# A change to a kernel

A Trainium2 kernel in Tile. Each change is traced through the code before it is run; then its result is given, and at the end why.

## The inputs

From the reference program:

~~~python
D_MODEL = 1024
BATCH = 1
SEQ = 256
DEPTH = 2
N_MEM = 256
HEAD_DIM = 64
MIX_WIDTH = 3 * D_MODEL // 4
MIX_HEADS = MIX_WIDTH // HEAD_DIM
MEM_HEADS = 4
MEM_WIDTH = MEM_HEADS * HEAD_DIM
NSA_KV_GROUPS = 4
NSA_GROUP_SIZE = MIX_HEADS // NSA_KV_GROUPS
KV_WIDTH = NSA_KV_GROUPS * HEAD_DIM
CMP_BLOCK = 32
CMP_STRIDE = 16
CMP_HIDDEN = 2 * HEAD_DIM
SEL_BLOCK = 64
SEL_TOPN = 16
WINDOW = 512
NSA_Q_BLOCK = 64
FORCE_SCORE = 1.0e4
NSA_IN = MIX_WIDTH + 6 * KV_WIDTH + 3 * MIX_HEADS + MEM_WIDTH
DECAY_LORA = 64
ICLR_LORA = 64
GATE_LORA = 160
RW_SHIFT = 3 * MIX_WIDTH + DECAY_LORA + ICLR_LORA + GATE_LORA
RW_IN = RW_SHIFT + MEM_WIDTH
GN_EPS = 64e-5
FFN_HIDDEN = -(-8 * D_MODEL // (3 * 256)) * 256
N_NSA = (DEPTH + 1) // 2
N_RWKV = DEPTH // 2
RMS_EPS = 1e-6
NEG_INF = -1e30
DEPTH_2 = 1
CHUNK = 128
N_SGU_GROUPS = 8
SGU_WIDTH = D_MODEL
SGU_GROUP_DIM = SGU_WIDTH // N_SGU_GROUPS
N_HEADS = 8
HEAD_DIM_2 = 128
ATTN_WIDTH = N_HEADS * HEAD_DIM_2
Q_BLOCK = 128
def setup_inputs(seed=0):
    out = dict(first_inputs(seed))
    for name, value in second_inputs(seed + 1).items():
        if name != "x":
            out[name + "_2"] = value
    return out
def setup_inputs(seed=0):
    import zlib
    import numpy as np
    out = dict(_drawn_inputs(seed))
    spreads = {}
    factors = {'norm_mem': 7.099,
     'rw_w2': 50.981,
     'rw_k_k': 24.576,
     'rw_lnx_b': 14.573,
     'nsa_gate_b': 3.416,
     'rw_a2': 3.084,
     'rw_k_a': 6.412,
     'rw_lnx_w': 7.101}
    for name, (base, spread) in spreads.items():
        noise = np.random.default_rng([zlib.crc32(name.encode()), seed]).standard_normal(out[name].shape)
        drawn = base * np.exp(spread * noise) if base else spread * noise
        out[name] = __import__('jax').numpy.asarray(drawn.astype(out[name].dtype))
    for name, factor in factors.items():
        out[name] = (out[name] * factor).astype(out[name].dtype)
    return out
~~~

## The kernel

This version passes the check below. Parts that the changes do not touch are left out, as marked.

~~~python
import math
from contextlib import ExitStack
import numpy as np
import concourse.bass as bass
import concourse.tile as tile
from concourse import mybir
from concourse._compat import with_exitstack
F32 = mybir.dt.float32
F32R = mybir.dt.float32r
AF = mybir.ActivationFunctionType
ALU = mybir.AluOpType
AX = mybir.AxisListType
I32 = mybir.dt.int32
P = 128
D = 1024
NC = D // P
S = 256
FFN = 2816
NJ = FFN // 256
MIX = 768
NP = MIX // P
RW_SHIFT = 3 * MIX + 64 + 64 + 160
NCMP = 15
PMAX = 1024
BIG = 1.0e30
DECAY = -math.exp(-0.5)
PC = {}
# ... lines 28 to 37 left out
NPC = _at
def _alibi(n):
    def pow2(m):
        start = 2.0 ** (-8.0 / m)
        return [start ** (i + 1) for i in range(m)]
    c = 2 ** int(math.floor(math.log2(n)))
    s = pow2(c)
    if c < n:
        s = s + pow2(2 * c)[0::2][: n - c]
    return np.asarray(s, dtype=np.float32)
HEADS = [3 * (2 * (p // 3) + par) + p % 3 for p in range(NP) for par in range(2)]
SLOPES = [float(v) for v in _alibi(12)[HEADS]]
def _row_blocks(k, w):
    return np.array_split(np.arange(k), -(-k // min(4, PMAX // w)))
@with_exitstack
def tile_kernel(ctx: ExitStack, tc: tile.TileContext, I, out, taps=None, upto=99):
    nc = tc.nc
    PS = bass.MemoryType.PSUM
    const = ctx.enter_context(tc.tile_pool(name="const", bufs=1))
    wpool = ctx.enter_context(tc.tile_pool(name="wpool", bufs=1))
    xpool = ctx.enter_context(tc.tile_pool(name="xpool", bufs=1))
    work = ctx.enter_context(tc.tile_pool(name="work", bufs=1))
    def pool(stack, name, side="left", space=None):
        kw = {} if space is None else {"space": space}
        return stack.enter_context(tc.tile_pool(name=name, bufs=1, side=side, reuse_waits="tile", **kw))
    def tap(name, ap):
        if taps is not None and name in taps:
            nc.gpsimd.dma_start(out=taps[name], in_=ap)
    pjs = ExitStack()
    pjp = {}
    def pj_banks(n):
        pjs.close()
        pjp.update(pool=pool(pjs, "pj", space=PS), n=n)
    def pj(name="pj"):
        return pjp["pool"].tile([P, 512], F32, tag="pj", name=name, bufs=pjp["n"])
    def f32(ap):
        return ap.bitcast(F32)
    def cload(name, shape, eng=None):
        t = const.tile(shape, F32, tag=name, name=name)
        (eng or nc.gpsimd).dma_start(out=t, in_=I[name])
        return t
    xT = xpool.tile([P, NC, S], F32, tag="xT", name="xT")
    for i in range(4):
        nc.scalar.dma_start(out=xT[:, 2 * i:2 * i + 2, :], in_=I["xT"][:, 2 * i:2 * i + 2, :])
    pch = cload("pch", [P, NPC])
    eye0 = work.tile([P, P], F32, tag="sq", name="eye0")
    nc.gpsimd.dma_start(out=eye0, in_=I["ident"])
    eye_r = const.tile([P, P], F32R, tag="eye_r", name="eye_r")
    nc.vector.tensor_copy(out=eye_r, in_=eye0)
    ident = f32(eye_r)
    ones = const.tile([P, P], F32, tag="ones", name="ones")
    nc.vector.memset(ones, 1.0)
    eps = const.tile([P, 1], F32, tag="eps", name="eps")
    nc.vector.memset(eps, 1e-6)
    def pc(name, c, n=P):
        return pch[:n, PC[name] + c:PC[name] + c + 1]
    class Stream:
        def __init__(self, name):
            self.ap = I[name]
            self.off = 0
        def piece(self, kk, w):
            subs = []
            for rows in _row_blocks(kk, w):
                n = len(rows) * w
                st = wpool.tile([P, PMAX], F32, tag="wst", name="wst", bufs=3)
                nc.sync.dma_start(
                    out=st[:, :n],
                    in_=self.ap[self.off:self.off + P * n].rearrange("(p f) -> p f", p=P),
                )
                self.off += P * n
                hi = wpool.tile([P, PMAX], F32R, tag="whi", name="whi", bufs=3)
                lo = wpool.tile([P, PMAX], F32R, tag="wlo", name="wlo", bufs=2)
                nc.scalar.copy(hi[:, :n], st[:, :n])
                nc.vector.tensor_tensor(out=lo[:, :n], in0=st[:, :n], in1=f32(hi[:, :n]), op=ALU.subtract)
                subs += [(hi, lo, r * w) for r in range(len(rows))]
            def part(k, c=slice(None)):
                hi, lo, o = subs[k]
                return hi[:, o:o + w][:, c], lo[:, o:o + w][:, c]
            return part
    def mm3(o, ah, al, bh, bl, start, stop):
        nc.tensor.matmul(o, lhsT=ah, rhs=bh, start=start, stop=False, skip_group_check=True)
        nc.tensor.matmul(o, lhsT=ah, rhs=bl, start=False, stop=False, skip_group_check=True)
        nc.tensor.matmul(o, lhsT=al, rhs=bh, start=False, stop=stop, skip_group_check=True)
    def proj_ch(x, piece, ps, nb=2, kk=NC):
        xh, xl = x
        for k in range(kk):
            for b in range(nb):
                wh, wl = piece(k, slice(b * P, (b + 1) * P))
                mm3(ps[:, b * S:(b + 1) * S], wh, wl, xh[:, k, :], xl[:, k, :],
                    k == 0 and b == 0, k == kk - 1 and b == nb - 1)
    def proj_tok(x, piece, pss, w, kk=NC):
        xh, xl = x
        one = pss[0] is pss[1]
        for k in range(kk):
            wh, wl = piece(k)
            for t in range(2):
                ts = slice(t * P, (t + 1) * P)
                o = pss[t][:, t * w:(t + 1) * w] if one else pss[t][:, :w]
                mm3(o, xh[:, k, ts], xl[:, k, ts], wh, wl,
                    k == 0 and (t == 0 or not one), k == kk - 1 and (t == 1 or not one))
    def transpose_to(dst, src):
        nc.tensor.transpose(dst, src, ident)
    def split_into(h, l, src, scale=None):
        if scale is None:
            nc.scalar.copy(h, src)
            nc.vector.tensor_tensor(out=l, in0=src, in1=f32(h), op=ALU.subtract)
        else:
            nc.scalar.activation(h, src, AF.Copy, scale=scale)
            nc.vector.scalar_tensor_tensor(out=l, in0=src, scalar=scale, in1=f32(h), op0=ALU.mult, op1=ALU.subtract)
    class Operand:
        def __init__(self, xp, name, gain, sq_gain=None):
            self.pool = xp
            self.h = xp.tile([P, NC, S], F32R, tag=name + "h", name=name + "h")
            self.l = xp.tile([P, NC, S], F32R, tag=name + "l", name=name + "l")
            self.name, self.gain, self.sq_gain = name, gain, sq_gain
            self.acc = work.tile([P, 2, S], F32, tag="acc", name=name + "acc")
            self.acc2 = work.tile([P, 2, S], F32, tag="acc2", name=name + "acc2") if sq_gain else None
        def pair(self, i, x):
            for c in (2 * i, 2 * i + 1):
                split_into(self.h[:, c, :], self.l[:, c, :], x[:, c, :], self.gain(c))
            add_squares(self.acc, i, x[:, 2 * i:2 * i + 2, :])
            if self.sq_gain:
                add_squares(self.acc2, i, x[:, 2 * i:2 * i + 2, :], lambda b: self.sq_gain(2 * i + b))
    def add_squares(acc, i, v, scale=None):
        sq = acc if i == 0 else work.tile([P, 2, S], F32, tag="sq", name="sq")
        if scale is None:
            nc.scalar.activation(sq, v, AF.Square)
        else:
            for b in range(2):
                nc.scalar.activation(sq[:, b, :], v[:, b, :], AF.Square, scale=scale(b))
        if i:
            nc.vector.tensor_tensor(out=acc, in0=acc, in1=sq, op=ALU.add)
    def small_rsqrt(v, n, name):
        r = xpool.tile([P, n], F32, tag=name, name=name)
        u = work.tile([P, n], F32, tag=f"{name}u", name=name + "u")
        h = work.tile([P, n], F32, tag=f"{name}h", name=name + "h")
# ... lines 174 to 186 left out
        return r
    def rstd(acc, name, tok=False, acc2=None, tag="rb", bank=pj):
        return rstd_spread(*rstd_token(acc, name, acc2, bank), name, tok, tag, bank)
    def rstd_token(acc, name, acc2=None, bank=pj):
        n = 4 if acc2 else 2
        ps = bank("ps_rt")
# ... lines 193 to 196 left out
        v = work.tile([P, n], F32, tag=name + "v", name=name + "v")
        nc.vector.tensor_scalar(out=v[:, 0:2], in0=ps[:, 0:2], scalar1=1.0 / D, scalar2=1e-6, op0=ALU.mult, op1=ALU.add)
        if acc2:
            q = work.tile([P, 2], F32, tag=name + "q", name=name + "q")
# ... lines 201 to 204 left out
        rep = work.tile([P, 4, P], F32, tag="sq", name=name + "rep")[:, :n, :]
        nc.vector.tensor_copy(out=rep, in_=rt.rearrange("p (t o) -> p t o", o=1).to_broadcast([P, n, P]))
        return rt, rep
    def rstd_spread(rt, rep, name, tok=False, tag="rb", bank=pj):
        n = rep.shape[1]
        ps = bank("ps_rb")
        for t in range(n):
            nc.tensor.transpose(ps[:, t * P:(t + 1) * P], rep[:, t, :], ident)
        out = []
        for i in range(n // 2):
            r = xpool.tile([P, 1, S], F32, tag=tag, name=f"{name}b{i}", bufs=2)
            nc.scalar.copy(r[:, 0, :], ps[:, i * S:(i + 1) * S])
            out.append((r, rt[:, 2 * i:2 * i + 2]) if tok else r)
        return out if n > 2 else out[0]
    def evac_ch(dst, ps, rb, nb=2, scale=None):
        src = ps[:, :nb * S].rearrange("p (b s) -> p b s", b=nb)
        rbb = rb.to_broadcast([P, nb, S])
        if scale is None:
            nc.vector.tensor_tensor(out=dst, in0=src, in1=rbb, op=ALU.mult)
        else:
            nc.vector.scalar_tensor_tensor(out=dst, in0=src, scalar=scale, in1=rbb,
                                           op0=ALU.mult, op1=ALU.mult)
    def out_proj(x, y, kk, s, op):
        for i in range(4):
            ps = pj()
            proj_ch(y, s.piece(kk, 256), ps, kk=kk)
            v = x[:, 2 * i:2 * i + 2, :]
            nc.vector.tensor_tensor(out=v, in0=ps.rearrange("p (b s) -> p b s", b=2), in1=v, op=ALU.add)
            if op is not None:
                op.pair(i, x)
    class PostNorm:
        def __init__(self, name, half):
            self.sums = xpool.tile([P, 2, 2], F32, tag=name + "s", name=name + "s")
            self.name, self.half = name, half
        def run(self, y, kk, s):
            for f in range(2):
                pss = [pj(), pj()]
                proj_tok(y, s.piece(kk, 512), pss, 512, kk)
                for t in range(2):
                    sq = work.tile([P, 512], F32, tag="sq", name="sq")
                    nc.scalar.activation(sq, pss[t], AF.Square, accum_out=self.sums[:, f, t:t + 1])
                    self.half(f, t, pss[t])
                if f == 0:
                    v = work.tile([P, 2], F32, tag="pnv", name="pnv")
# ... lines 249 to 253 left out
    def out_proj_norm(wk, x, y, kk, s, gname, op):
        ps = {}
        r = PostNorm("pn0", lambda f, t, p: ps.update({(f, t): p})).run(y, kk, s)
        yo = wk.tile([P, 2, D], F32, tag="yo", name="yo")
# ... lines 258 to 274 left out
    def final_proj_norm(wk, x, y, kk, s, gain, dst):
        g = wk.tile([P, D], F32, tag="gain", name="gain")
        nc.gpsimd.dma_start(out=g, in_=gain.partition_broadcast(P))
        xt = wk.tile([P, 2, D], F32, tag="xt", name="xt")
# ... lines 279 to 284 left out
        yo = wk.tile([P, 2, D], F32, tag="yo", name="yo")
        def half(f, t, ps):
            fs = slice(f * 512, (f + 1) * 512)
            nc.vector.tensor_tensor(out=yo[:, t, fs], in0=ps, in1=g[:, fs], op=ALU.mult)
# ... lines 289 to 299 left out
    def ffn_in(fp, op, name, s_in):
        hh = fp.tile([P, 2 * NJ, S], F32R, tag="ffh", name="ffh")
        hl = fp.tile([P, 2 * NJ, S], F32R, tag="ffl", name="ffl")
        x = (op.h, op.l)
        ps = {}
        def project(n):
            ps[n] = pj()
            proj_ch(x, s_in.piece(NC, 256), ps[n])
        ps[0], ps[1] = pj(), pj()
        piece = s_in.piece(NC, 512)
# ... lines 310 to 315 left out
        for j in range(NJ):
# ... lines 317 to 319 left out
            if j == 0:
                r = rstd_token(op.acc, name)
                project(2)
                rb = rstd_spread(*r, name)
            gps, ups = ps[2 * j], ps[2 * j + 1]
            g = fp.tile([P, 2, S], F32, tag="ffg", name="ffg", bufs=2)
            evac_ch(g, gps, rb)
            nc.scalar.activation(g, g, AF.Silu)
            u = fp.tile([P, 2, S], F32, tag="ffu", name="ffu", bufs=2)
            evac_ch(u, ups, rb)
            (nc.vector if j == NJ - 1 else nc.gpsimd).tensor_tensor(out=u, in0=u, in1=g, op=ALU.mult)
            js = slice(2 * j, 2 * j + 2)
            split_into(hh[:, js, :], hl[:, js, :], u)
        return hh, hl
    def mem_kv(i, mem, rbm, rtm, wk, kpool):
        s = Stream(f"w_mem_kv_{i}")
        op = (wk.tile([P, NC, S], F32R, tag="mnh", name="mnh"), wk.tile([P, NC, S], F32R, tag="mnl", name="mnl"))
        for c in range(NC):
            split_into(op[0][:, c, :], op[1][:, c, :], mem[:, c, :], pc(f"norm_mem_{i}", c))
        kT = kpool.tile([P, 2, S], F32, tag=f"memk{i}", name=f"memk{i}")
        v = kpool.tile([P, 2, S], F32, tag=f"memv{i}", name=f"memv{i}")
        ps = pj()
        proj_ch(op, s.piece(NC, 256), ps)
        evac_ch(kT, ps, rbm)
        ps = pj()
        proj_tok(op, s.piece(NC, 256), [ps, ps], 256)
        for t in range(2):
            nc.scalar.activation(v[:, t, :], ps[:, t * 256:(t + 1) * 256], AF.Copy, scale=rtm[:, t:t + 1])
        return kT, v
    def cross(wk, bank, qT, kT, v, tags=("xpr", "xpT0", "xpT1")):
        for b in range(2):
            pTs = []
            for par in range(2):
                h0 = 64 * par
                S_ = bank("S")
                for t in range(2):
                    nc.tensor.matmul(S_[:, t * S:(t + 1) * S], lhsT=qT[h0:h0 + 64, b, t * P:(t + 1) * P],
                                     rhs=kT[h0:h0 + 64, b, :], start=True, stop=True)
                nm = wk.tile([P, 2], F32, tag="xnm", name="xnm", bufs=4)
                nc.vector.tensor_reduce(out=nm, in_=S_.rearrange("p (t m) -> p t m", t=2), axis=AX.X,
                                        op=ALU.max, negate=True)
                pr = wk.tile([P, 2, S], F32, tag=tags[0], name="xpr")
                sm = wk.tile([P, 2], F32, tag="xsm", name="xsm", bufs=4)
                for t in range(2):
                    nc.scalar.activation(pr[:, t, :], S_[:, t * S:(t + 1) * S], AF.Exp,
                                         bias=nm[:, t:t + 1], accum_out=sm[:, t:t + 1])
                nc.vector.reciprocal(sm, sm)
                for t in range(2):
                    nc.vector.tensor_scalar_mul(pr[:, t, :], pr[:, t, :], sm[:, t:t + 1])
                tp = bank("tp")
                for mt in range(2):
                    for t in range(2):
                        transpose_to(tp[:, mt * S + t * P:mt * S + (t + 1) * P], pr[:, t, mt * P:(mt + 1) * P])
                pT = wk.tile([P, 2, S], F32, tag=tags[1 + par], name="xpT")
                nc.scalar.copy(pT, tp.rearrange("p (m s) -> p m s", m=2))
                pTs.append(pT)
            O = bank("O")
            for mt in range(2):
                for par in range(2):
                    h0 = 64 * par
                    hd = 2 * b + par
                    nc.tensor.matmul(O[h0:h0 + 64, :S], lhsT=v[:, mt, hd * 64:(hd + 1) * 64],
                                     rhs=pTs[par][:, mt, :], start=(mt == 0), stop=(mt == 1), skip_group_check=True)
            yield b, O
    def banker(pp, sizes):
        tags = {n: (t, b) for t, b, ns in sizes for n in ns}
        def bank(name):
            t, b = tags[name]
            return pp.tile([P, 512], F32, tag=t, name=name, bufs=b)
        return bank
    right = ExitStack()
    def operand(name, gain, sq_gain=None, keep=False):
        if not keep:
            right.close()
        return Operand(pool(right, name, "right"), name, gain, sq_gain)
    pj_banks(3)
    op = operand("hn0", lambda c: pc("norm1_0", c))
    for i in range(4):
        op.pair(i, xT)
    hn = (op.h, op.l)
    s_nsa = Stream("nsa_w_in")
    left = ExitStack()
    yp = pool(left, "y0")
    yh = yp.tile([P, NC, S], F32R, tag="yh", name="yh")
    yl = yp.tile([P, NC, S], F32R, tag="yl", name="yl")
    with ExitStack() as ph:
        ap_ = pool(ph, "nsa")
        bank = banker(pool(ph, "nsap", space=PS), (
            ("s", 2, ("S", "c")), ("t", 2, ("tp",)), ("o", 1, ("O",))))
        def t_(shape, name, dt=F32, bufs=1):
            return ap_.tile(shape, dt, tag=name, name=name, bufs=bufs)
        pcT = t_([P, 3, S], "pcT")
        BL = t_([P, 3, 4, 64], "BL")
# ... lines 413 to 423 left out
        def c_(shape, name, dt=F32, bufs=1):
            return cp_.tile(shape, dt, tag=name, name=name, bufs=bufs)
        w1 = c_([P, 2, 16, P], "cmp_w1")
# ... lines 427 to 440 left out
        nc.gpsimd.dma_start(out=dist, in_=I["dist"])
        tab = t_([P, 12, 384], "tab_a")
        for i, slope in enumerate(SLOPES):
            nc.gpsimd.tensor_scalar(out=tab[:, i, :], in0=dist, scalar1=-slope, scalar2=None, op0=ALU.mult)
        kcT = c_([P, 2, S], "kcT")
        vcT = c_([P, 2, S], "vcT")
        pss = []
        for i in range(2):
            pss.append(pj())
            proj_ch(hn, s_nsa.piece(NC, 256), pss[i])
            nc.sync.dma_start(out=w1[:, i], in_=I["cmp_w1"][:, i])
        rb, rt = rstd(op.acc, "rb0", tok=True, bank=lambda n: bank("O"))
        evac_ch(kcT, pss[0], rb)
        evac_ch(vcT, pss[1], rb)
        hid = c_([P, 2, 4, NCMP], "hid")
        for kv, src in ((0, kcT), (1, vcT)):
            X = c_([P, 5, S], "cmpX")
            nc.gpsimd.memset(X[:, 4, :], 0.0)
            nc.gpsimd.memset(X[64:128, 0:4, S - 1:S], 0.0)
            nc.gpsimd.tensor_copy(
                out=X[:, 4, 0:32].rearrange("p (j two) -> p j two", two=2)[:, :, 0:1],
                in_=posr[:, kv, :].rearrange("p (j o) -> p j o", o=1),
            )
            for g in range(4):
# ... lines 465 to 479 left out
        ps = bank("c")
# ... lines 481 to 503 left out
        pss = [pj(), pj()]
# ... lines 505 to 511 left out
        ps = bank("c")
# ... lines 513 to 542 left out
        at_ = pool(ph, "attn")
        memT = at_.tile([P, NC, S], F32, tag="memT", name="memT")
# ... lines 545 to 549 left out
        ps = pj()
# ... lines 551 to 553 left out
        def attend(p):
            gp = p // 3
            O = bank("O")
            nc.tensor.matmul(O[:, :S], lhsT=BL[:, p // 2, 2 * (p % 2):2 * (p % 2) + 2, :].rearrange("p a d -> p (a d)"),
                             rhs=pcT[:, p // 2, :], start=True, stop=False, skip_group_check=True)
            for br, kT, v in ((0, ksT, vs), (1, kwT, vw)):
                pTs = []
                for par in range(2):
                    hh = 2 * p + par
                    hs = slice(64 * par, 64 * par + 64)
                    nm = at_.tile([P, 2], F32, tag="anm", name="anm", bufs=4)
                    sm = at_.tile([P, 2], F32, tag="asm", name="asm", bufs=4)
                    pr = at_.tile([P, 384], F32, tag="apr", name="apr", bufs=3)
                    S_ = bank("S")
                    nc.tensor.matmul(S_[:, 0:P], lhsT=qT[hs, p, 0:P], rhs=kT[hs, gp, 0:P], start=True, stop=True)
                    nc.tensor.matmul(S_[:, P:384], lhsT=qT[hs, p, P:S], rhs=kT[hs, gp, :], start=True, stop=True)
                    ss = at_.tile([P, 384], F32, tag="ass", name="ass", bufs=3)
                    for t, cs in ((0, slice(0, P)), (1, slice(P, 384))):
                        nc.vector.tensor_tensor_reduce(
                            out=ss[:, cs], in0=S_[:, cs], in1=tab[:, hh, cs], scale=-1.0, scalar=3.0e38,
                            op0=ALU.add, op1=ALU.min, accum_out=nm[:, t:t + 1])
                        nc.scalar.activation(pr[:, cs], ss[:, cs], AF.Exp, scale=-1.0,
                                             bias=nm[:, t:t + 1], accum_out=sm[:, t:t + 1])
                    nc.vector.reciprocal(sm, sm)
                    nc.vector.tensor_tensor(
                        out=sm, in0=sm,
                        in1=gat[:, :, 12:36].rearrange("p t (b h) -> p b t h", b=2)[:, br, :, hh], op=ALU.mult)
                    for t, cs in ((0, slice(0, P)), (1, slice(P, 384))):
                        nc.vector.tensor_scalar_mul(pr[:, cs], pr[:, cs], sm[:, t:t + 1])
                    tp = bank("tp")
                    for i in range(3):
                        transpose_to(tp[:, i * P:(i + 1) * P], pr[:, i * P:(i + 1) * P])
                    pT = at_.tile([P, 384], F32, tag="apT", name="apT", bufs=4)
                    nc.scalar.copy(pT, tp[:, :384])
                    pTs.append(pT)
                for k in range(2):
                    for par in range(2):
                        g = 2 * gp + par
                        hs = slice(64 * par, 64 * par + 64)
                        nc.tensor.matmul(O[hs, k * P:S], lhsT=v[:, k, g * 64:(g + 1) * 64],
                                         rhs=pTs[par][:, k * S:S + k * P],
                                         start=False, stop=(br == 1 and k == 1), skip_group_check=True)
            c = p if p < 4 else p + 2
            split_into(yh[:, c, :], yl[:, c, :], O[:, :S])
        for p in range(4):
            attend(p)
        ps = pj()
        proj_ch(hn, s_nsa.piece(NC, 256), ps)
        evac_ch(qmT, ps, rb, scale=0.125)
        accm = work.tile([P, 2, S], F32, tag="acc2", name="accm")
        for i in range(4):
            add_squares(accm, i, memT[:, 2 * i:2 * i + 2, :])
        rbm, rtm = rstd(accm, "rbm", tok=True)
        memk0, memv0 = mem_kv(0, memT, rbm, rtm, at_, at_)
        for b, O in cross(at_, bank, qmT, memk0, memv0):
            split_into(yh[:, 4 + b, :], yl[:, 4 + b, :], O[:, :S])
        for p in (4, 5):
            attend(p)
        s_wo = Stream("w_o_0")
        out_proj(xT, (yh, yl), 6, s_wo, None)
        memk1, memv1 = mem_kv(1, memT, rbm, rtm, at_, xpool)
    pj_banks(7)
    op = operand("hn1", lambda c: pc("norm2_0", c))
    out_proj(xT, (yh[:, 6:8], yl[:, 6:8]), 2, s_wo, op)
    left.close()
    tap("x_mix0", xT)
    if upto == 0:
        nc.sync.dma_start(out=out, in_=xT)
        left.close()
        right.close()
        pjs.close()
        return
    def ffn(op, i, nxt):
        with ExitStack() as st:
            fp = pool(st, f"ffn{i}")
            hid_ = ffn_in(fp, op, f"rbf{i}", Stream(f"w_ffn_in_{i}"))
            op = nxt() if nxt else None
            out_proj(xT, hid_, 2 * NJ, Stream(f"w_ffn_out_{i}"), op)
        return op
    def loads(name, shapes):
        lp = pool(left, name)
        out = []
        for n, shape in shapes:
            t = lp.tile(shape, F32, tag=n, name=n)
# ... lines 638 to 657 left out
    hn = (op.h, op.l)
    with ExitStack() as ph:
        rp = pool(ph, "rwkv", "right")
        bank = banker(pool(ph, "rwkvp", space=PS), (
            ("e", 2, ("e", "O")), ("i", 2, ("i", "S", "tp")), ("c", 2, ("c",))))
        def t_(shape, name, dt=F32, bufs=1):
            return rp.tile(shape, dt, tag=name, name=name, bufs=bufs)
# ... lines 665 to 671 left out
        VIEW = lambda t: t.rearrange("p b (c s) -> p (b c) s", s=64)
        KR = (slice(0, 64), slice(64, P))
        BR = (slice(64, P), slice(0, 64))
        flat = lambda t: t.rearrange("p b s -> p (b s)")
        quad = lambda ps: ps.rearrange("p (i t) -> p i t", i=4)
        M = t_([P, 8, P], "M")
# ... lines 678 to 681 left out
        rb = rstd(op.acc, "rb2", bank=lambda n: bank("c"))
# ... lines 683 to 687 left out
        def shifted(ps, nb, mu0, name, rows=P, bufs=1):
            z = t_([P, 2, S + 1], "z", bufs=2)
            nc.gpsimd.memset(z[:rows, :nb, 0:1], 0.0)
            nc.vector.tensor_tensor(out=z[:rows, :nb, 1:], in0=ps[:rows, :nb * S].rearrange("p (b s) -> p b s", b=nb),
                                    in1=rb[:rows].to_broadcast([rows, nb, S]), op=ALU.mult)
            d = t_([P, 2, S], "zd")
            nc.gpsimd.tensor_tensor(out=d[:rows, :nb], in0=z[:rows, :nb, 0:S], in1=z[:rows, :nb, 1:], op=ALU.subtract)
            m = t_([P, nb, S], name, bufs=bufs)
            for b in range(nb):
                nc.vector.scalar_tensor_tensor(out=m[:rows, b, :], in0=d[:rows, b, :], scalar=pc("mu", mu0 + b, rows),
                                               in1=z[:rows, b, 1:], op0=ALU.mult, op1=ALU.add)
            return m
# ... lines 700 to 704 left out
        def project():
            out = []
            for _ in range(3):
                ps = pj()
                proj_ch(hn, s_rw.piece(NC, 256), ps)
                out.append(ps)
            return out
        def head_rsqrt(src, name, scale, add, op1, bank_):
            ps = bank_()
            for i in range(4):
# ... lines 715 to 726 left out
        def elementwise(j):
# ... lines 728 to 762 left out
            AR = t_([P, 8, 2, 64], "AR")
            KB = t_([P, 8, 3, 64], "KB")
# ... lines 765 to 776 left out
            def kb(h, n):
                return KB[64 * h:64 * h + 64, n, 1 - h:3 - h, :].rearrange("p a s -> p (a s)")
            SC = t_([P, 8, 2, P], "SC", bufs=2)
# ... lines 780 to 792 left out
            VU = t_([P, 8, 2, 64], "VU", bufs=2)
# ... lines 794 to 829 left out
        def inverse(j, g):
            n0 = 4 * g
            fl = lambda t: t.rearrange("p i t -> p (i t)")
            T, X, E = (t_([P, 4, P], f"{nm}{g}") for nm in ("T", "X", "V"))
            SC, TF = st_[j]["SC"], st_[j]["TF"]
            def mm(lh, rh):
                ps = bank("i")
                for i in range(4):
                    nc.tensor.matmul(ps[:, i * P:(i + 1) * P], lhsT=lh[:, i, :], rhs=rh[:, i, :], start=True, stop=True)
                return ps
            def tr(src):
                ps = bank("i")
                for i in range(4):
                    transpose_to(ps[:, i * P:(i + 1) * P], src[:, i, :])
                return ps
            A_ = M[:, n0:n0 + 4, :]
# ... lines 846 to 855 left out
            X = t_([P, 4, P], f"X{g}")
# ... lines 857 to 861 left out
            for l in range(1, 5):
# ... lines 863 to 865 left out
                X, V = (t_([P, 4, P], f"{nm}{g}") for nm in ("X", "V"))
# ... lines 867 to 874 left out
        def invert(j):
            st_[j]["TF"] = t_([P, 8, P], "TF")
            gens = [inverse(j, 0), inverse(j, 1)]
            while gens:
                for ge in list(gens):
                    if next(ge, StopIteration) is StopIteration:
                        gens.remove(ge)
        def chunks(j):
# ... lines 883 to 885 left out
            for c in range(4):
# ... lines 887 to 933 left out
                if c < 3:
                    St = St2
            cbk = lambda: bank("c")
            ps = cbk()
            nc.tensor.matmul(ps, lhsT=cent, rhs=flat(y), start=True, stop=True)
# ... lines 939 to 943 left out
            nc.vector.tensor_tensor(out=y, in0=y, in1=st_[j]["bv"], op=ALU.add)
            return y
        ys = []
        for j in range(3):
            elementwise(j)
            invert(j)
            ys.append(chunks(j))
        qmT = t_([P, 2, S], "zk")
        ps = pj()
        proj_ch(hn, s_rw.piece(NC, 256), ps)
        evac_ch(qmT, ps, rb, scale=0.125)
        yh = op.pool.tile([P, NC, S], F32R, tag="hn2h", name="yh")
        yl = op.pool.tile([P, NC, S], F32R, tag="hn2l", name="yl")
        for i, j in ((0, 0), (1, 1), (3, 2)):
            split_into(yh[:, 2 * i:2 * i + 2, :], yl[:, 2 * i:2 * i + 2, :], ys[j])
        for b, O in cross(rp, bank, qmT, memk1, memv1, ("cu", "pn", "kn")):
            split_into(yh[:, 4 + b, :], yl[:, 4 + b, :], O[:, :S])
        s_wo = Stream("w_o_1")
        out_proj(xT, (yh, yl), 6, s_wo, None)
    pj_banks(7)
    op = operand("hn3", lambda c: pc("norm2_1", c), keep=True)
# ... lines 965 to 973 left out
    fg = const.tile([P, NC], F32, tag="fg", name="fg")
    nc.vector.tensor_tensor(out=fg, in0=pch[:, PC["final_norm"]:PC["final_norm"] + NC],
                            in1=pch[:, PC["mix_pre_g"]:PC["mix_pre_g"] + NC], op=ALU.mult)
    wsp, bsp, bfr, caus, tri = loads("mxc", (
        ("w_spatial", [P, 8, P]), ("b_spatial", [P, 8, P]), ("b_forget", [P, 8]), ("caus", [P, 384]), ("tri", [P, S])))
# ... lines 979 to 986 left out
    hn = (op.h, op.l)
    pj_banks(3)
    yp = pool(left, "y2")
    yh = yp.tile([P, NC, S], F32R, tag="yh", name="yh")
    yl = yp.tile([P, NC, S], F32R, tag="yl", name="yl")
    with ExitStack() as ph:
        bp = pool(ph, "mix2")
        bank = banker(pool(ph, "mix2p", space=PS), (
            ("s", 2, ("S",)), ("t", 1, ("tp",)), ("o", 1, ("O",)), ("m", 1, ("m",))))
        def t_(shape, name, dt=F32, bufs=1):
            return bp.tile(shape, dt, tag=name, name=name, bufs=bufs)
# ... lines 998 to 1001 left out
        lf = t_([P, 2, 8], "lf")
        lf2 = t_([P, 2, 8], "lf2")
        for j in range(4):
# ... lines 1005 to 1009 left out
            for t in range(2):
                o = 0 if j == 0 else t * 256
                nc.scalar.activation(va[:, t, j * 256:(j + 1) * 256], pss[t][:, o:o + 256], AF.Copy, scale=rt[:, t:t + 1])
                if j == 0:
                    nc.vector.scalar_tensor_tensor(out=lf[:, t, :], in0=pss[t][:, 256:264], scalar=rt[:, t:t + 1],
                                                   in1=bfr, op0=ALU.mult, op1=ALU.add)
        nc.vector.scalar_tensor_tensor(out=lf2, in0=lf, scalar=-1.0, in1=lf, op0=ALU.mult, op1=ALU.min)
        nc.scalar.activation(lf2, lf2, AF.Exp)
        nc.scalar.activation(lf2, lf2, AF.Ln, bias=1.0)
        nc.vector.scalar_tensor_tensor(out=lf, in0=lf, scalar=0.0, in1=lf2, op0=ALU.min, op1=ALU.subtract)
        nlf = t_([P, 2, 8, P], "nlf")
        for t in range(2):
            nc.vector.tensor_scalar(out=nlf[:, t], in0=lf[:, t, :].rearrange("p (h o) -> p h o", o=1).to_broadcast([P, 8, P]),
                                    scalar1=-1.0, scalar2=None, op0=ALU.mult)
        for c in range(NC):
            nc.vector.scalar_tensor_tensor(out=xT[:, c, :], in0=xT[:, c, :], scalar=pc("final_norm", c),
                                           in1=r1[:, 0, :], op0=ALU.mult, op1=ALU.mult)
        yb = t_([P, 8, S], "yb")
        for j in range(4):
            q = t_([P, 2, S], "q2", bufs=2)
            k = t_([P, 2, S], "k2", bufs=2)
            ps = pj()
            proj_ch(hn, s_in.piece(NC, 256), ps)
            evac_ch(q, ps, rb, scale=float(np.float32(P ** -0.5)))
            ps = pj()
            proj_ch(hn, s_in.piece(NC, 256), ps)
            evac_ch(k, ps, rb)
            for b in range(2):
                h = 2 * j + b
                S_ = bank("S")
                nc.tensor.matmul(S_[:, 0:P], lhsT=q[:, b, 0:P], rhs=k[:, b, 0:P], start=True, stop=False)
                nc.tensor.matmul(S_[:, 0:P], lhsT=nlf[:, 0, h, :], rhs=tri[:, 0:P], start=False, stop=True)
                nc.tensor.matmul(S_[:, P:384], lhsT=q[:, b, P:S], rhs=k[:, b, :], start=True, stop=False)
                nc.tensor.matmul(S_[:, P:384], lhsT=nlf[:, 0, h, :], rhs=tri, start=False, stop=False)
                nc.tensor.matmul(S_[:, S:384], lhsT=nlf[:, 1, h, :], rhs=tri[:, 0:P], start=False, stop=True)
                ss = t_([P, 384], "ss", bufs=2)
                pr = t_([P, 384], "pr", bufs=2)
                nm = t_([P, 2], "nm", bufs=4)
                sm = t_([P, 2], "sm", bufs=4)
                for t, cs in ((0, slice(0, P)), (1, slice(P, 384))):
                    nc.vector.tensor_tensor_reduce(
                        out=ss[:, cs], in0=S_[:, cs], in1=caus[:, cs], scale=-1.0, scalar=3.0e38,
                        op0=ALU.add, op1=ALU.min, accum_out=nm[:, t:t + 1])
                    nc.scalar.activation(pr[:, cs], ss[:, cs], AF.Exp, scale=-1.0, bias=nm[:, t:t + 1],
                                         accum_out=sm[:, t:t + 1])
                nc.vector.reciprocal(sm, sm)
# ... lines 1056 to 1062 left out
                O = bank("O")
# ... lines 1064 to 1075 left out
        st = t_([P, 2, 2, 6], "bst")
# ... lines 1077 to 1127 left out
def _f(a):
    return np.ascontiguousarray(np.asarray(a, dtype=np.float32))
def _pieces(w, widths):
    k = w.shape[0] // P
    w = w.reshape(k, P, w.shape[1])
    outs, c = [], 0
    for n in widths:
        for r in _row_blocks(k, n):
            outs.append(w[r, :, c:c + n].transpose(1, 0, 2).reshape(-1))
        c += n
    assert c == w.shape[2]
    return np.concatenate(outs)
def _out(w):
    return _pieces(w, [256] * 4)
def _cols(v, n):
    return np.asarray(v).reshape(n, P).T
# ... lines 1144 to 1159 left out
    s_, t_ = q[:, None] % 64, q[None, :] % 64
    c["scm"] = np.where(q[None, :] < 64, s_ < t_, s_ <= t_).astype(np.float32)
    same = (q[:, None] // 64 == q[None, :] // 64)
# ... lines 1163 to 1172 left out
def layout(i):
    g = lambda n: np.asarray(i[n])
    a = dict(_consts())
    ch = lambda x: x.T.reshape(NC, P, S).transpose(1, 0, 2)
# ... lines 1177 to 1193 left out
    a["cmp_pos"] = g("nsa_cmp_pos")[0].reshape(2, 16, P).transpose(2, 0, 1)
    a["cmp_w1"] = g("nsa_cmp_w1")[0].reshape(2, 16, P, P).transpose(2, 0, 1, 3)
    w2 = g("nsa_cmp_w2")[0]
    a["cmp_w2k"] = np.concatenate([w2[0], w2[0]], axis=1)
# ... lines 1198 to 1200 left out
    for l, mix in enumerate((heads, wo[1][:768])):
        a[f"w_o_{l}"] = np.concatenate([_out(np.concatenate([mix[:512], wo[l][768:]], axis=0)), _out(mix[512:])])
    for l in range(2):
        a[f"w_mem_kv_{l}"] = _pieces(g("w_mem_kv")[l], [256, 256])
        wi = g("w_ffn_in")[l].reshape(D, 2, NJ, 256).transpose(0, 2, 1, 3).reshape(D, 2 * FFN)
        a[f"w_ffn_in_{l}"] = _pieces(wi, [512] + [256] * (2 * NJ - 2))
        a[f"w_ffn_out_{l}"] = _out(g("w_ffn_out")[l])
    w = g("rw_w_in")[0]
    blk = lambda o, j: w[:, o + 256 * j:o + 256 * (j + 1)]
    a["rw_w_in"] = _pieces(
        np.concatenate([w[:, 2304:2432], w[:, 2432:2592]]
                       + [blk(o, j) for j in range(3) for o in (0, 768, 1536)] + [w[:, 2592:]], axis=1),
# ... lines 1213 to 1217 left out
    at = dict(u=0, vs=1024, q=2048, k=3072, va=4096, ga=5120, gb=6144)
# ... lines 1219 to 1233 left out
def kernel(**inputs):
    import concourse.bacc as bacc
    from concourse.bass_utils import run_bass_kernel_spmd
    arrays = layout(inputs)
    nc = bacc.Bacc("TRN2", target_bir_lowering=False, num_devices=1)
    aps = {k: nc.dram_tensor(k, a.shape, F32, kind="ExternalInput").ap() for k, a in arrays.items()}
    o = nc.dram_tensor("out", (P, 2, D), F32, kind="ExternalOutput").ap()
    with tile.TileContext(nc, schedule_with_timeline_sim=True) as tc:
        tile_kernel(tc, aps, o)
    r = run_bass_kernel_spmd(nc, [arrays], core_ids=[0])
    return np.ascontiguousarray(r.results[0]["out"].transpose(1, 0, 2)).reshape(1, S, D)
~~~

## The check

Each version is built for the chip and then run in the instruction-level simulator with its race detector on. The run must end, and the outputs must be finite and agree with the reference within bounds. A version can fail by a data race, a semaphore race, a deadlock, NaN or inf, wrong values, a read of memory that it has not written, or a refusal by the build. The simulator fills memory that was never written with NaN and refuses most reads of bytes that still belong to an earlier tile. Tile gives a tile its slot at its first write; tiles of one tag take their slots in the order in which the code first writes them, while other ready work may be reordered; a deadlock over slots is found when the kernel is built. The race detector takes semaphore waits and drains, with what follows from them, as order. Queue order serves between TensorE's matmuls and transposes, except in the row-tile case below; on another engine it does not order a compute instruction's write after an earlier compute instruction's read, whatever the distance. It also counts as data races, when nothing orders them, two engines on one PSUM bank and 32-partition quadrant, reads included; two matmuls from different row tiles of one tiling mode into one bank and quadrant; and two Pool instructions in which different Q7 cores both read or both write the same 16 partitions, the cores being counted from each operand's start partition. A wait on an engine's compute instruction covers its earlier compute instructions. Most reads of SBUF or PSUM bytes last written under another tensor's name are refused, padding included.

## Change 1, to the kernel above

~~~diff
--- before.py
+++ after.py
@@ -77,9 +77,10 @@
         (eng or nc.gpsimd).dma_start(out=t, in_=I[name])
         return t
     xT = xpool.tile([P, NC, S], F32, tag="xT", name="xT")
-    for i in range(4):
-        nc.scalar.dma_start(out=xT[:, 2 * i:2 * i + 2, :], in_=I["xT"][:, 2 * i:2 * i + 2, :])
-    pch = cload("pch", [P, NPC])
+    def load_x(i):
+        nc.sync.dma_start(out=xT[:, 2 * i:2 * i + 2, :], in_=I["xT"][:, 2 * i:2 * i + 2, :])
+    load_x(0)
+    pch = cload("pch", [P, NPC], nc.scalar)
     eye0 = work.tile([P, P], F32, tag="sq", name="eye0")
     nc.gpsimd.dma_start(out=eye0, in_=I["ident"])
     eye_r = const.tile([P, P], F32R, tag="eye_r", name="eye_r")
@@ -94,7 +95,7 @@
     class Stream:
         def __init__(self, name):
             self.ap = I[name]
-            self.off = 0
+            self.off, self.cut = 0, PMAX
         def piece(self, kk, w):
             subs = []
             for rows in _row_blocks(kk, w):
@@ -107,8 +108,10 @@
                 self.off += P * n
                 hi = wpool.tile([P, PMAX], F32R, tag="whi", name="whi", bufs=3)
                 lo = wpool.tile([P, PMAX], F32R, tag="wlo", name="wlo", bufs=2)
-                nc.scalar.copy(hi[:, :n], st[:, :n])
-                nc.vector.tensor_tensor(out=lo[:, :n], in0=st[:, :n], in1=f32(hi[:, :n]), op=ALU.subtract)
+                for o in range(0, n, self.cut):
+                    c = slice(o, min(n, o + self.cut))
+                    nc.scalar.copy(hi[:, c], st[:, c])
+                    nc.vector.tensor_tensor(out=lo[:, c], in0=st[:, c], in1=f32(hi[:, c]), op=ALU.subtract)
                 subs += [(hi, lo, r * w) for r in range(len(rows))]
             def part(k, c=slice(None)):
                 hi, lo, o = subs[k]
@@ -212,7 +215,7 @@
             nc.tensor.transpose(ps[:, t * P:(t + 1) * P], rep[:, t, :], ident)
         out = []
         for i in range(n // 2):
-            r = xpool.tile([P, 1, S], F32, tag=tag, name=f"{name}b{i}", bufs=2)
+            r = xpool.tile([P, 1, S], F32, tag=tag, name=f"{name}b{i}", bufs=2 if tag == "rb" else 1)
             nc.scalar.copy(r[:, 0, :], ps[:, i * S:(i + 1) * S])
             out.append((r, rt[:, 2 * i:2 * i + 2]) if tok else r)
         return out if n > 2 else out[0]
@@ -331,20 +334,29 @@
             js = slice(2 * j, 2 * j + 2)
             split_into(hh[:, js, :], hl[:, js, :], u)
         return hh, hl
-    def mem_kv(i, mem, rbm, rtm, wk, kpool):
-        s = Stream(f"w_mem_kv_{i}")
-        op = (wk.tile([P, NC, S], F32R, tag="mnh", name="mnh"), wk.tile([P, NC, S], F32R, tag="mnl", name="mnl"))
-        for c in range(NC):
-            split_into(op[0][:, c, :], op[1][:, c, :], mem[:, c, :], pc(f"norm_mem_{i}", c))
+    def mem_kv(i, mem, new, rbm, rtm, kpool):
+        piece = Stream(f"w_mem_kv_{i}").piece(NC, 512)
+        pk, pv = pj(), pj()
+        for j in range(4):
+            src, (h, l) = mem(j), new(j)
+            for c in range(2):
+                split_into(h[:, c, :], l[:, c, :], src[:, c, :], pc(f"norm_mem_{i}", 2 * j + c))
+            for c in range(2):
+                k = 2 * j + c
+                for b in range(2):
+                    wh, wl = piece(k, slice(b * P, (b + 1) * P))
+                    mm3(pk[:, b * S:(b + 1) * S], wh, wl, h[:, c, :], l[:, c, :],
+                        k == 0 and b == 0, k == NC - 1 and b == 1)
+                wh, wl = piece(k, slice(256, 512))
+                for t in range(2):
+                    ts = slice(t * P, (t + 1) * P)
+                    mm3(pv[:, t * 256:(t + 1) * 256], h[:, c, ts], l[:, c, ts], wh, wl,
+                        k == 0 and t == 0, k == NC - 1 and t == 1)
         kT = kpool.tile([P, 2, S], F32, tag=f"memk{i}", name=f"memk{i}")
         v = kpool.tile([P, 2, S], F32, tag=f"memv{i}", name=f"memv{i}")
-        ps = pj()
-        proj_ch(op, s.piece(NC, 256), ps)
-        evac_ch(kT, ps, rbm)
-        ps = pj()
-        proj_tok(op, s.piece(NC, 256), [ps, ps], 256)
+        evac_ch(kT, pk, rbm)
         for t in range(2):
-            nc.scalar.activation(v[:, t, :], ps[:, t * 256:(t + 1) * 256], AF.Copy, scale=rtm[:, t:t + 1])
+            nc.scalar.activation(v[:, t, :], pv[:, t * 256:(t + 1) * 256], AF.Copy, scale=rtm[:, t:t + 1])
         return kT, v
     def cross(wk, bank, qT, kT, v, tags=("xpr", "xpT0", "xpT1")):
         for b in range(2):
@@ -394,10 +406,15 @@
         return Operand(pool(right, name, "right"), name, gain, sq_gain)
     pj_banks(3)
     op = operand("hn0", lambda c: pc("norm1_0", c))
+    s_nsa = Stream("nsa_w_in")
+    s_nsa.cut = 256
+    first = s_nsa.piece(NC, 256)
+    s_nsa.cut = PMAX
     for i in range(4):
+        if i:
+            load_x(i)
         op.pair(i, xT)
     hn = (op.h, op.l)
-    s_nsa = Stream("nsa_w_in")
     left = ExitStack()
     yp = pool(left, "y0")
     yh = yp.tile([P, NC, S], F32R, tag="yh", name="yh")
@@ -441,14 +458,16 @@
         nc.gpsimd.dma_start(out=dist, in_=I["dist"])
         tab = t_([P, 12, 384], "tab_a")
         for i, slope in enumerate(SLOPES):
+            if i % 2 == 0 and i < 8:
+                kv, j = i // 4, i // 2 % 2 * 8
+                nc.gpsimd.dma_start(out=w1[:, kv, j:j + 8], in_=I["cmp_w1"][:, kv, j:j + 8])
             nc.gpsimd.tensor_scalar(out=tab[:, i, :], in0=dist, scalar1=-slope, scalar2=None, op0=ALU.mult)
         kcT = c_([P, 2, S], "kcT")
         vcT = c_([P, 2, S], "vcT")
         pss = []
         for i in range(2):
-            pss.append(pj())
-            proj_ch(hn, s_nsa.piece(NC, 256), pss[i])
-            nc.sync.dma_start(out=w1[:, i], in_=I["cmp_w1"][:, i])
+            pss.append(bank("tp"))
+            proj_ch(hn, s_nsa.piece(NC, 256) if i else first, pss[i])
         rb, rt = rstd(op.acc, "rb0", tok=True, bank=lambda n: bank("O"))
         evac_ch(kcT, pss[0], rb)
         evac_ch(vcT, pss[1], rb)
@@ -603,15 +622,16 @@
         accm = work.tile([P, 2, S], F32, tag="acc2", name="accm")
         for i in range(4):
             add_squares(accm, i, memT[:, 2 * i:2 * i + 2, :])
-        rbm, rtm = rstd(accm, "rbm", tok=True)
-        memk0, memv0 = mem_kv(0, memT, rbm, rtm, at_, at_)
+        rbm, rtm = rstd(accm, "rbm", tok=True, tag="rmem")
+        memk0, memv0 = mem_kv(0, lambda j: memT[:, 2 * j:2 * j + 2, :],
+                              lambda j: [at_.tile([P, 2, S], F32R, tag=n, name=n, bufs=2) for n in ("mnh", "mnl")],
+                              rbm, rtm, at_)
         for b, O in cross(at_, bank, qmT, memk0, memv0):
             split_into(yh[:, 4 + b, :], yl[:, 4 + b, :], O[:, :S])
         for p in (4, 5):
             attend(p)
         s_wo = Stream("w_o_0")
         out_proj(xT, (yh, yl), 6, s_wo, None)
-        memk1, memv1 = mem_kv(1, memT, rbm, rtm, at_, xpool)
     pj_banks(7)
     op = operand("hn1", lambda c: pc("norm2_0", c))
     out_proj(xT, (yh[:, 6:8], yl[:, 6:8]), 2, s_wo, op)
@@ -944,10 +964,25 @@
             nc.vector.tensor_tensor(out=y, in0=y, in1=st_[j]["bv"], op=ALU.add)
             return y
         ys = []
+        def mem1():
+            def load(j):
+                t = t_([P, 2, S], ("zr", "zk")[j % 2], F32)
+                nc.gpsimd.dma_start(out=t, in_=I["memT"][:, 2 * j:2 * j + 2, :])
+                return t
+            pe = [i for i in nc.cur_bb.bb.instructions if i.engine == mybir.EngineType.PE][-31]
+            with tc.issue_after(pe):
+                return mem_kv(1, load, lambda j: [t_([P, 2, S], n, F32R) for n in (("sg", "a"), ("cu", "pn"))[j % 2]],
+                              rbm, rtm, rp)
         for j in range(3):
             elementwise(j)
+            if j == 2 and False:
+                memk1, memv1 = mem1()
             invert(j)
+            if j == 2 and True:
+                memk1, memv1 = mem1()
             ys.append(chunks(j))
+        if False:
+            memk1, memv1 = mem1()
         qmT = t_([P, 2, S], "zk")
         ps = pj()
         proj_ch(hn, s_rw.piece(NC, 256), ps)
@@ -1017,10 +1052,15 @@
         nc.scalar.activation(lf2, lf2, AF.Exp)
         nc.scalar.activation(lf2, lf2, AF.Ln, bias=1.0)
         nc.vector.scalar_tensor_tensor(out=lf, in0=lf, scalar=0.0, in1=lf2, op0=ALU.min, op1=ALU.subtract)
-        nlf = t_([P, 2, 8, P], "nlf")
-        for t in range(2):
-            nc.vector.tensor_scalar(out=nlf[:, t], in0=lf[:, t, :].rearrange("p (h o) -> p h o", o=1).to_broadcast([P, 8, P]),
-                                    scalar1=-1.0, scalar2=None, op0=ALU.mult)
+        ps = bank("m")
+        nc.tensor.matmul(ps[:8, :S], lhsT=lf[:, 0, :], rhs=tri, start=True, stop=False, skip_group_check=True)
+        nc.tensor.matmul(ps[:8, P:S], lhsT=lf[:, 1, :], rhs=tri[:, 0:P], start=False, stop=True, skip_group_check=True)
+        ch = t_([8, 384], "ch", F32R)
+        cl = t_([8, 384], "cl", F32R)
+        for cs, n in ((slice(0, P), P), (slice(P, 384), S)):
+            nc.scalar.activation(ch[:, cs], ps[:8, 0:n], AF.Copy, scale=-1.0)
+            nc.vector.scalar_tensor_tensor(out=cl[:, cs], in0=ps[:8, 0:n], scalar=-1.0, in1=f32(ch[:, cs]),
+                                           op0=ALU.mult, op1=ALU.subtract)
         for c in range(NC):
             nc.vector.scalar_tensor_tensor(out=xT[:, c, :], in0=xT[:, c, :], scalar=pc("final_norm", c),
                                            in1=r1[:, 0, :], op0=ALU.mult, op1=ALU.mult)
@@ -1037,11 +1077,13 @@
             for b in range(2):
                 h = 2 * j + b
                 S_ = bank("S")
-                nc.tensor.matmul(S_[:, 0:P], lhsT=q[:, b, 0:P], rhs=k[:, b, 0:P], start=True, stop=False)
-                nc.tensor.matmul(S_[:, 0:P], lhsT=nlf[:, 0, h, :], rhs=tri[:, 0:P], start=False, stop=True)
-                nc.tensor.matmul(S_[:, P:384], lhsT=q[:, b, P:S], rhs=k[:, b, :], start=True, stop=False)
-                nc.tensor.matmul(S_[:, P:384], lhsT=nlf[:, 0, h, :], rhs=tri, start=False, stop=False)
-                nc.tensor.matmul(S_[:, S:384], lhsT=nlf[:, 1, h, :], rhs=tri[:, 0:P], start=False, stop=True)
+                sel = eye_r[:8, h:h + 1].to_broadcast([8, P])
+                nc.tensor.matmul(S_[:, 0:384], lhsT=sel, rhs=ch, start=True, stop=False, skip_group_check=True)
+                nc.tensor.matmul(S_[:, 0:384], lhsT=sel, rhs=cl, start=False, stop=False, skip_group_check=True)
+                nc.tensor.matmul(S_[:, 0:P], lhsT=q[:, b, 0:P], rhs=k[:, b, 0:P], start=False, stop=True,
+                                 skip_group_check=True)
+                nc.tensor.matmul(S_[:, P:384], lhsT=q[:, b, P:S], rhs=k[:, b, :], start=False, stop=True,
+                                 skip_group_check=True)
                 ss = t_([P, 384], "ss", bufs=2)
                 pr = t_([P, 384], "pr", bufs=2)
                 nm = t_([P, 2], "nm", bufs=4)
@@ -1201,7 +1243,7 @@
     for l, mix in enumerate((heads, wo[1][:768])):
         a[f"w_o_{l}"] = np.concatenate([_out(np.concatenate([mix[:512], wo[l][768:]], axis=0)), _out(mix[512:])])
     for l in range(2):
-        a[f"w_mem_kv_{l}"] = _pieces(g("w_mem_kv")[l], [256, 256])
+        a[f"w_mem_kv_{l}"] = _pieces(g("w_mem_kv")[l], [512])
         wi = g("w_ffn_in")[l].reshape(D, 2, NJ, 256).transpose(0, 2, 1, 3).reshape(D, 2 * FFN)
         a[f"w_ffn_in_{l}"] = _pieces(wi, [512] + [256] * (2 * NJ - 2))
         a[f"w_ffn_out_{l}"] = _out(g("w_ffn_out")[l])
~~~

### Trace

1. The diff, in order.
 - The `xT` loads move from scalar to sync, with `load_x(0)` early and 1 to 3 in the pair loop. `pch` moves to the scalar queue.
 - `Stream` gains `cut`, which splits the hi/lo work into column slices of `whi`/`wlo`.
 - `rstd_spread` gives 1 slot to tags other than `rb`.
 - `mem_kv` uses one 512-wide piece, two `pj` banks and pair-sized `h`/`l` tiles.
 - The first NSA piece is built before the pair loop.
 - `w1` is loaded in four Pool DMAs. The first two projections use tag `t`.
 - `rbm` takes tag `rmem`. `memk1`/`memv1` move into the rwkv pool, with `mem1` between `invert(2)` and `chunks(2)`.
 - The forget-gate term becomes `ch`/`cl` and a selector matmul.
 - The host packs `w_mem_kv` with width 512.

2. Does each `xT` pair get written before it is read? `load_x(0)` writes channels 0:2. In the loop, `if i: load_x(i)` comes before `op.pair(i, xT)`: i=1 writes 2:4 and i=3 writes 6:8. Tile makes the reader wait on the full DMA count, and both queues are HWDGE. `pch` is one whole write before any `pc` read. Covered.

3. Is the cut loop complete? `_row_blocks(8,256)` uses min(4, 4)=4, so it gives two blocks with n=1024. At cut 256 the slices are 0:256, 256:512, 512:768 and 768:1024. At cut 1024 there is one slice, and for a smaller n, `min(n, ...)` bounds it. Every column of `hi` and `lo` that `part` reads is written.

4. Can the early piece starve the ring? It needs 2 `wst`, 2 `whi` and 2 `wlo` slots, and `wlo` has exactly 2. Its readers are the i=0 projection matmuls, which need only `hn` and a `t` bank. The next piece is requested after those matmuls in the code. The stream offset order is unchanged over the printed lines. Lines 413 to 440 are partly left out, and no printed line takes a piece between.

5. Banks in the first phase: `pj` 3 + `s` 2 + `t` 2 + `o` 1 = 8. The two projections take both `t` slots, and `rstd` takes `O`. The evacuations into `kcT` and `vcT` need only `rb`, so nothing needs a third `t` slot before they free them.

6. `w1` indices: i=0 gives kv 0, j 0; i=2 gives (0,8); i=4 gives (1,0); i=6 gives (1,8). The ranges 0:8 and 8:16 for both kv cover all of `[P,2,16,P]`. A plain Pool DMA is legal, and Tile orders it before the compression matmuls.

7. `mem_kv` layout. Host: `_pieces(w,[512])` packs `_row_blocks(8,512)`, with min(4, 1024//512)=2, so four blocks of 2 rows and n=1024. Device: the same function and width. `piece(k, slice(0,128))` and `slice(128,256)` are the K columns; `slice(256,512)` is V, matching the former [256, 256] split. DRAM offsets are 128·1024 per block on both sides.

8. Accumulation flags. In `pk`, k=0, b=0 starts the bank. b=1 has start false on cleared bits, so it overwrites and then adds, as the Trainium skill's PSUM page states for `first_mm`. `pv` behaves likewise with t. The middle trip k=4 has no start, and k=7 stops at b=1 and t=1. The two interleaved groups are in different `pj` banks, so neither start clears the other's bits.

9. Slots in `mem_kv(0)`: `mnh`/`mnl` have 2 buffers. j=2 waits for j=0's matmuls, which precede it on TensorE. Weight blocks: j uses block j alone, so block 2's `wlo` waits for j=0's matmuls, and these need only blocks 0 and 1. No cycle. Two `pj` banks out of 3 suffice.

10. Life of `rbm`: `rmem` has one slot and one printed user, and it stays in `xpool` until `mem1`. `rtm` comes from `small_rsqrt` under name `rbm`, also in `xpool`. Could another call have a tag other than `rb` and two results? The four-column call sits in left-out lines 1005 to 1009. With the default tag it still has 2 slots; every printed call with another tag has n=2.

11. `mem1` tiles. j=0: `zr`, `sg`, `a`. j=1: `zk`, `cu`, `pn`. j=2 reuses the first set after j=0's matmuls. Does `chunks(2)` still read an old tile of these tags? `chunks` and `elementwise` are partly left out. The printed ones it uses are `st_[j]` entries such as `bv`, and its `cent` matmul. Even a late reader would only delay the new tile's first write, since chunk work uses `c` banks in the printed lines, not `pj` or `wpool`. After the loop, `zk` for `qmT` and `cu`/`pn` for `cross` come later in tag order, once the memory matmuls end.

12. PSUM in that phase: 2+2+2 leaves two banks for `pj`. `pk` and `pv` need two. The left-out `pj_banks` line decides the number. `project` fills three `pj` tiles per j before `mem1`, and `elementwise(2)` evacuates them without needing `mem1`. The following `qmT` projection waits for the evacuations of `pk`/`pv`, which need only `rbm`/`rtm`.

13. `issue_after(pe)`: `[-31]` picks an already traced TensorE instruction, with `invert(2)` just traced, and the edge points forward only. The new matmuls do not feed anything before it, so this edge closes no cycle. `I["memT"]` has its layout in left-out lines, but the earlier `memT` tile has the same `[P,NC,S]` shape. `memk1`/`memv1` live in `rp`, and `cross` reads them inside the same `with`.

14. Forget sums. `ps[:8,:256]` = lf0ᵀ·tri with start, then `ps[:8,128:256]` adds lf1ᵀ·tri[:,0:128]. Old: the row-broadcast −lf0 against tri, and −lf1 on columns 256:384, which are keys 128:255. New `ch[:,0:128]` = −ps[0:128] and `ch[:,128:384]` = −ps[0:256]. Column for column equal, and hi+lo preserves precision. The ScalarE and VectorE reads share bank `m`: a collision? `cl` reads `ch`, and Tile serialises two engines in a bank across the two trips. Ordered.

15. Selector matmul. `eye_r[:8,h:h+1]` broadcast to [8,128] gives out[q,s]=ch[h,s]; h reaches 7, inside 8 partitions. Both operands are F32R in SBUF and start at partition 0. Is the zero column step legal for the stationary side? The column step range the Trainium skill's TensorE page gives for fast weight load includes 0. The start over 0:384 clears the bank and sets those bits, so q·k adds on 0:128 and 128:384. K=8 and K=128 both begin at row 0, so no second row tile of one mode occurs.

16. Space: `nlf` leaves (8 KiB) and 3 KiB enters; memory operands shrink from 16 to 8 KiB; `rmem` adds 1 KiB. Growth is small if `sg`, `a`, `cu` and `pn` are existing tags; `cu` and `pn` already serve `cross`.

17. Weighing: no certain fault emerges. The riskiest access is `mem1`'s reuse of `sg`/`a` and both `pj` banks before `chunks(2)`, closed as far as printed by the slot release and by `chunks` using only other banks. The forecast is a pass, with a slot deadlock as the remaining doubt.

Verdict before the run: it passes the check (chance of passing: 77 in 100).

### Result

The version passed the check.

## Why change 1 passed

A near version deadlocked:

~~~text
DeadlockException: Deadlock detected!
Tile rbmb0_1404 (needed by I-1405, InstTensorCopy from kernel.py::216) is waiting for a slot of tag 'rbm' of pool 'xpool' (bufs=1); all of that tag's slots are held by rbm_1385.
Tile pj_1889 (needed by I-1902, InstMatmult from kernel.py::118) is waiting for a slot of tag 'pj' (without tag= or offset=, a tile's tag is its name) of pool 'pj' (bufs=3); all of that tag's slots are held by pj_1430, pj_1839, ps_rb_1401.
[cut]
~~~

From that version to this one (the hunks that bear on the fault; 9 others are left out):

~~~diff
--- before.py
+++ after.py
@@ -613,5 +623,5 @@
         for i in range(4):
             add_squares(accm, i, memT[:, 2 * i:2 * i + 2, :])
-        rbm, rtm = rstd(accm, "rbm", tok=True, tag="rbm")
+        rbm, rtm = rstd(accm, "rbm", tok=True, tag="rmem")
         memk0, memv0 = mem_kv(0, lambda j: memT[:, 2 * j:2 * j + 2, :],
                               lambda j: [at_.tile([P, 2, S], F32R, tag=n, name=n, bufs=2) for n in ("mnh", "mnl")],
~~~

The easiest break is the tag of the broadcast row in `rbm, rtm = rstd(accm, "rbm", tok=True, tag="rmem")`. `small_rsqrt` allocates `r = xpool.tile([P, n], F32, tag=name, name=name)`, so the name `rbm` is already a one-slot tag of `xpool`. `rstd_spread` gives every tag other than `rb` one slot, in the same pool.

The near version passed `tag="rbm"`. Its message shows `rbmb0_1404`, first written by I-1405 (`nc.scalar.copy(r[:, 0, :], ...)`), waiting for tag `rbm`, held by `rbm_1385`. That holder is the token column that `rt[:, 2 * i:2 * i + 2]` hands on as `rtm`. Its later readers are the `scale=rtm[:, t:t + 1]` activations in both `mem_kv` calls. Those of the second call, which in this version is in the rwkv phase, come behind work that needs the row, so it cannot be freed first. I-1405 also reads `ps_rb_1401`, which therefore keeps a `pj` bank, and I-1902 starves; that `pj_1430` and `pj_1839` belong to neighbouring projections is likely.

With `rmem` the row has its own slot and both tiles live together. The kernel before the change used the default tag `rb`, with two slots, apart from `rbm`. The rule, that tiles of one tag in one pool share its slots, comes from the message and the code.

On a chip. No chip run of this version is shown, and a pass in the simulator leaves that open.

The trace in hindsight. The forecast was right. Step 10 came nearest: it put `rmem` and the token tile "under name `rbm`, also in `xpool`" side by side, but never said that an equal tag would deadlock. Step 17 ranked another access as riskiest.

Step 9 is false in "these need only blocks 0 and 1": with 2 rows per block, the j=0 matmuls read k=0 and k=1, block 0 only. Its absence of a cycle stands. Step 15 draws the legality of a zero column step from the range for fast weight load; that range only says when the fast load applies, and the page excludes FP32 weights from it, so the step did not show that `sel` is accepted.

Step 11 rested on left-out `chunks` and `elementwise` lines, step 12 on the unseen `pj_banks` line and the unseen calls of `project`, step 16 on existing `sg` and `a` tags. The pass settles slots and space for this build, and the selector matmul's acceptance and values in the simulator.

To carry over. When a helper's tile gets a new tag, compare it with every tag in the same pool, including those built from a name argument, and check whether the current holder is still read after the new tile's first write.
